# Two-layer trunk with feed-forward blocks, a hybrid sequence mixer and gated projections

A Trainium2 kernel in Tile, and a series of changes to it. Each change is traced through the code, then its result is given.

The hidden state stays in SBUF as `hT`, and weight tiles other than `lw`, most of them loaded through tag `wr` (three slots), are split into a high and a low part, so that each product with them takes three matmuls, as in `mm3`. `ffn` computes its gate and up products, except for the first pair when `plain` is set, by a seven-product block scheme whose raw tiles are `raw1`, `raw2` and `raw3`, with groups placed on the `gh`, `wh` and `sh` tags. `ffn` is a generator: `mixer` and `ple` advance it as `ahead`, so that its first weights are loaded and split while the earlier block still finishes. The PE runs in program order under `tc.manual_schedule`, and so do the Scalar and Vector engines inside `ffn`'s `with tc.manual_schedule(engines=inner)`; elsewhere the other engines are ordered by tracked reads and writes of tiles, and slots of a tag are handed out in the order of first writes.

## The inputs

The reference program's inputs, by name, type and shape:

~~~text
x: float32 [1, 512, 1024]
p: float32 [2, 1, 512, 256]
ffn1_norm: float32 [2, 1024]
ffn1_w_gate: float32 [2, 1024, 2816]
ffn1_w_up: float32 [2, 1024, 2816]
ffn1_w_down: float32 [2, 2816, 1024]
mix_norm: float32 [2, 1024]
w_in: float32 [2, 1024, 2312]
lru_conv_w: float32 [2, 4, 256]
lru_conv_b: float32 [2, 256]
lru_w_a: float32 [2, 4, 64, 64]
lru_b_a: float32 [2, 256]
lru_w_x: float32 [2, 4, 64, 64]
lru_b_x: float32 [2, 256]
lru_lambda: float32 [2, 256]
attn_sinks: float32 [2, 8]
rel_bias: float32 [32, 8]
dn_conv_w: float32 [2, 4, 768]
dn_a_log: float32 [2, 4]
dn_dt_bias: float32 [2, 4]
dn_norm: float32 [2, 64]
w_out: float32 [2, 1024, 1024]
ffn2_norm: float32 [2, 1024]
ffn2_w_gate: float32 [2, 1024, 2816]
ffn2_w_up: float32 [2, 1024, 2816]
ffn2_w_down: float32 [2, 2816, 1024]
ple_norm: float32 [2, 1024]
ple_w_gate: float32 [2, 1024, 1024]
ple_w_proj: float32 [2, 256, 1024]
final_norm: float32 [1024]
~~~

## The kernel

This version passes the check below. Parts that the changes do not touch are left out, as marked.

~~~python
from contextlib import ExitStack
import numpy as np
import concourse.bass as bass
import concourse.tile as tile
from concourse import mybir
from concourse._compat import with_exitstack
F32 = mybir.dt.float32
F32R = mybir.dt.float32r
BF16 = mybir.dt.bfloat16
I32 = mybir.dt.int32
U32 = mybir.dt.uint32
AF = mybir.ActivationFunctionType
ALU = mybir.AluOpType
PSUM = bass.MemoryType.PSUM
L = 2
S = 512
D = 1024
KD = 8
F = 2816
NF = 22
NT = 4
EPS = 1e-6
NEG = -1.0e30
C_F1, C_MX, C_F2, C_PL = 0, 8, 16, 24
C_LCW, C_LCB, C_LBA, C_LBX, C_LAM = 32, 40, 42, 44, 46
C_DCW = 48
C_DTB, C_ALG, C_SNK, C_DNN = 72, 76, 80, 88
NPAR = 152
ORDER = 'x0 x1 q0 c0 q1 k0 w0 q2 c1 l0 g1 q3 b0 g0 w1 w2 r0 o0 b1 w3 r1 a2 b2 h1 w4 p2 a3 r2 b3 w5 p3 a4 b4 r3 s1 w6 p4 a5 r4 b5 w7 h0 p5 a6 b6 r5 b7 a7 p6 r6 p7 r7 s0'.split()
GAPS = [5.0, 2.5, 1, 4.0, 0, 5.5, 6.5, 9.0, 3.5, 3.0, 2.0, 3.5, 1, 0, 1.0, 1.0, 0.5, 0, 0.5, 0.5, 0, 3.0, 3.5, 0.5, 2.5, 0, 1.5, 1.0, 1.5, 0, 1, 0.5, 0, 5.5]
OPT = {'pta': 'V', 'ptb': 'A', 'es': 'VAAG', 'uw': 'A', 'pn': 'A', 'bt': 'VA', 'sx': 'V', 'g2': 'G', 'wlo': 'GGVGVGVGG'}
AT0 = (-1, 2)
AT1 = (7, 11)
NP = NF // 2
ROUNDS = ((0, 5), (5, 11))
NX = 4
NT28 = 28
K_ID, K_ONE, K_TRI, K_BLK, K_HLF, K_LVL, K_D16, K_B16, K_M16 = 0, 128, 256, 384, 512, 768, 1024, 1040, 1048
NCON = 1050
ALL = slice(0, S)
H = S // 2
HALVES = [slice(0, H), slice(H, S)]
PAIRED = (0, 4, 1, 5, 2, 6, 3, 7)
@with_exitstack
def trunk(ctx: ExitStack, tc: tile.TileContext, a):
    nc = tc.nc
    V, A, G, T = nc.vector, nc.scalar, nc.gpsimd, nc.tensor
    con = ctx.enter_context(tc.tile_pool(name="con", bufs=1))
    per = ctx.enter_context(tc.tile_pool(name="per", bufs=1))
    wrp = ctx.enter_context(tc.tile_pool(name="wrp", bufs=3))
    whp = ctx.enter_context(tc.tile_pool(name="whp", bufs=2))
    banks = ctx.enter_context(tc.tile_pool(name="banks", bufs=8, space=PSUM))
    def bank(shape, name):
        return banks.tile(shape, F32, tag="b", name=name)
    ctx.enter_context(tc.manual_schedule(engines={mybir.EngineType.PE}))
    cst = con.tile([128, NCON], F32, name="cst")
    par = con.tile([128, L, NPAR], F32, name="par")
    fin = con.tile([128, KD], F32, name="fin")
    hT = per.tile([128, KD, S], F32, name="hT")
# ... lines 60 to 62 left out
    ones_r = con.tile([128, 128], F32R, name="ones_r")
    def load_x(ks):
        for k in ks:
            nc.sync.dma_start(out=hT[:, k, :], in_=a["x"][:, k, :])
# ... lines 67 to 74 left out
    warm = con.tile([128, 128], BF16, name="warm")
# ... lines 76 to 80 left out
    def bc(ap, shape):
        return ap.to_broadcast(shape)
    def weight(src, k, n, via=None, raw=None):
        if raw is None:
            raw = wrp.tile([128, k, n], F32, tag="wr", name="wr")
            nc.sync.dma_start(out=raw, in_=src)
        hi = whp.tile([128, k, n], F32R, tag="wh", name="wh")
        lo = whp.tile([128, k, n], F32R, tag="wl", name="wl")
        with tc.high_priority():
            A.activation(out=hi, in_=raw, func=AF.Copy)
            (via or V).tensor_tensor(out=lo, in0=raw, in1=hi.bitcast(F32), op=ALU.subtract)
        return hi, lo
    def split(x, hi, lo):
        A.activation(out=hi, in_=x, func=AF.Copy)
        V.tensor_tensor(out=lo, in0=x, in1=hi.bitcast(F32), op=ALU.subtract)
    def copy(eng, out, in_, scale=1.0):
        if eng == "A":
            A.activation(out=out, in_=in_, func=AF.Copy, scale=scale)
        else:
# ... lines 100 to 102 left out
            else:
                e.tensor_scalar(out=out, in0=in_, scalar1=scale, scalar2=None, op0=ALU.mult)
    def eng(c):
        return V if c == "V" else G
    def mm3(out, wh, wl, xh, xl, start, stop):
        T.matmul(out=out, lhsT=wh, rhs=xh, start=start, stop=False)
        T.matmul(out=out, lhsT=wh, rhs=xl, start=False, stop=False)
        T.matmul(out=out, lhsT=wl, rhs=xh, start=False, stop=stop)
    def rsqrt(v, n, pool, tag):
        y = pool.tile([128, n], F32, tag=tag + "y", name=tag + "y")
        b = pool.tile([128, n], F32, tag=tag + "b", name=tag + "b")
        yi = pool.tile([128, n], I32, tag=tag + "i", name=tag + "i")
# ... lines 115 to 127 left out
    def log1p(z, n, pool, tag):
        s = pool.tile([128, n], F32, tag=tag + "s", name=tag + "s")
        q = pool.tile([128, n], F32, tag=tag + "q", name=tag + "q")
        r = pool.tile([128, n], F32, tag=tag + "r", name=tag + "r")
# ... lines 132 to 140 left out
    def softplus(x, n, pool, tag):
        z = pool.tile([128, n], F32, tag=tag + "z", name=tag + "z")
        m = pool.tile([128, n], F32, tag=tag + "m", name=tag + "m")
# ... lines 144 to 149 left out
    def place(n, dtype=F32R):
        return per.tile([128, S], dtype, tag=f"T{n}", name=f"T{n}")
    def wide(n):
        return per.tile([128, 2, S], F32R, tag=f"X{n}", name=f"X{n}")
    def operand():
        x = [wide(k) for k in range(KD)]
        return [t[:, 0, :] for t in x], [t[:, 1, :] for t in x]
    class Combined:
        def __init__(self):
            self.t = {}
        def at(self, part, n):
            i = NT28 // 2 * part + n
            if i not in self.t:
                self.t[i] = place(i)
            return self.t[i]
        def __call__(self, part, name, q):
            if name == "B11":
                return self.at(part, 12 + q // 2)[:, H * (q % 2):H * (q % 2) + H]
            n, c = {"B22": (0, 0), "B21": (0, H), "T3": (1, 0), "t2": (1, H), "t1": (2, 0), "T4": (2, H)}[name]
            return self.at(part, 3 * q + n)[:, c:c + H]
        def both(self, part, n, q):
            return self.at(part, 3 * q + n)
    class Norm:
        def __init__(self, gain, combined):
            self.gain = gain
            self.acc = per.tile([128, S], F32, tag="acc", name="acc")
            self.x = None
            if combined:
                self.x = Combined()
                self.raw = {}
                self.neg = per.tile([128, KD], F32, tag="neg", name="neg")
                V.tensor_scalar(out=self.neg, in0=gain, scalar1=-1.0, scalar2=None, op0=ALU.mult)
        def take_operand(self):
            if not self.x:
                self.xh, self.xl = operand()
        def gained(self, k, cs, hi, lo):
            h, gk = hT[:, k, cs], self.gain[:, k:k + 1]
            A.activation(out=hi, in_=h, func=AF.Copy, scale=gk)
            V.scalar_tensor_tensor(out=lo, in0=h, scalar=gk, in1=hi.bitcast(F32), op0=ALU.mult, op1=ALU.subtract)
        def split(self, k, t512, cs=ALL):
            if not self.x:
                self.gained(k, cs, self.xh[k][:, cs], self.xl[k][:, cs])
            elif k < 4:
                if cs.stop == S:
                    self.plain(k, cs)
                    self.upper(k, t512)
            else:
                self.plain(k, cs)
                self.lower(k - 4, cs)
# ... lines 199 to 237 left out
        def add(self, k, t512):
            if k == 0:
                self.take_operand()
            self.split(k, t512)
            self.square(k, t512)
        def sums(self, t512, cs=ALL):
# ... lines 244 to 248 left out
            v = per.tile([128, NT], F32, tag="nv", name="nv")
            V.tensor_scalar(out=v[:, 0:n], in0=ps[:, 0:n, 0], scalar1=1.0 / D, scalar2=EPS, op0=ALU.mult, op1=ALU.add)
            self.rc = rsqrt(v[:, 0:n], n, per, "n")
            rh = per.tile([128, NT], F32R, tag="rh", name="rh")[:, 0:n]
            rl = per.tile([128, NT], F32R, tag="rl", name="rl")[:, 0:n]
# ... lines 254 to 265 left out
        def rows(self, cs=ALL):
# ... lines 267 to 269 left out
            self.rb = per.tile([128, S], F32, tag="rb", name="rb")[:, cs]
            A.activation(out=self.rb, in_=self.pr, func=AF.Copy)
            return self.rb
    def ffn(l, which, at=AT1):
        with ExitStack() as es:
            fp = es.enter_context(tc.tile_pool(name="ffn", bufs=1, reuse_waits="tile"))
            turn = iter(range(1 << 20))
            rows = []
            def t512(name, dtype=F32):
                if dtype == F32:
                    return ft.tile([128, S], dtype, tag=("cg", "cu")[next(turn) % 2], name=name)
                if not rows:
                    t = ft.tile([128, 2, S], dtype, tag="th", name=name)
# ... lines 283 to 285 left out
            def group(k, n):
                i = next(groups) % 5
                if i > 2:
                    return [whp.tile([128, k, n], F32R, tag=t, name=t) for t in ("wh", "wl")]
                return [fp.tile([128, k, n], F32R, tag=t, name=t, bufs=3) for t in ("gh", "gl")]
            def halfgroup():
                return [fp.tile([128, 4, 128], F32R, tag=t, name=t, bufs=2) for t in ("sh", "sl")]
            def loaded(src, k):
                raw = wrp.tile([128, k, 128], F32, tag="wr", name="wr")
                nc.sync.dma_start(out=raw, in_=src)
                return raw
            def grouped(raw, k):
                w = group(k, 128)
                split(raw, *w)
                return w
            def load(u):
                j, m = units[u]
                src = a[f"{m}{which}"][l, j]
                if u not in raw1:
                    raw1[u] = loaded(src[:, 0:8], 8)
                    if u:
                        raw3[u] = wrp.tile([128, 8, 128], F32, tag="wr", name="wr")
                    else:
                        raw3[u] = fp.tile([128, 8, 128], F32, tag="r2", name="r3", bufs=3)
                    nc.sync.dma_start(out=raw3[u][:, 0:4], in_=src[:, 12:16])
            def load2(u):
                if u < len(units) and u not in raw2:
                    j, m = units[u]
                    src = a[f"{m}{which}"][l, j]
                    r2 = raw2[u] = fp.tile([128, 8, 128], F32, tag="r2", name="r2", bufs=3)
                    nc.sync.dma_start(out=r2, in_=src[:, 4:12])
                    G.dma_start(out=r2.rearrange("p k n -> p (k n)"), in_=src[:, 8:16].rearrange("p k n -> p (k n)"),
                                accum_op=ALU.add)
            class Weights:
                def __init__(self, u):
                    self.r = raw1[u], raw2[u], raw3[u]
                    self.d = None
                    self.w = {}
                    self.g = {}
                def __getitem__(self, n):
                    return self.w[n]
                def room(self, n):
                    self.g[n] = halfgroup() if n == "d" else group(8, 128)
                def of(self, n):
                    r1, r2, r3 = self.r
                    return {"a": (r1, "A12", "A11"), "b": (r2, "S3", "S1"), "c": (r3, "A22", "S2"), "d": (self.d, "S4")}[n]
                def hi(self, n):
                    A.activation(out=self.g[n][0], in_=self.of(n)[0], func=AF.Copy)
                def lo(self, n):
                    raw, *names = self.of(n)
                    g = self.g[n]
                    V.tensor_tensor(out=g[1], in0=raw, in1=g[0].bitcast(F32), op=ALU.subtract)
                    for i, name in enumerate(names):
                        self.w[name] = [t[:, 4 * i:4 * i + 4] for t in g]
                def s2(self):
                    r1, r2, r3 = self.r
                    V.tensor_tensor(out=r3[:, 4:8], in0=r2[:, 4:8], in1=r1[:, 4:8], op=ALU.add)
                def s4(self, r=1):
                    r1, r2, r3 = self.r
                    self.d = self.r[r][:, 0:4]
                    V.tensor_tensor(out=self.d, in0=r3[:, 4:8], in1=r1[:, 0:4], op=ALU.add)
                def part(self, n):
                    self.room(n)
                    self.hi(n)
                    self.lo(n)
# ... lines 351 to 357 left out
            def product(ps, w, wn, xn, start, stop, qs=range(4)):
                (wh, wl), more = w[wn], not (start and stop)
                for q in qs:
                    xh, xl = x(0, xn, q), x(1, xn, q)
                    for i, (l_, r_) in enumerate(((wh, xh), (wh, xl), (wl, xh))):
                        T.matmul(out=ps, lhsT=l_[:, q, :], rhs=r_, start=start and q == 0 and i == 0,
                                 stop=stop and q == 3 and i == 2, skip_group_check=more)
            count = iter(range(1 << 20))
            def taken():
                n = next(count)
                if n == at[0]:
                    norm.sums(t512)
                if n == at[1]:
                    norm.rows()
            class Gating:
                def __init__(self, cg, cu, hilo):
                    self.cg, self.cu, self.hilo = cg, cu, hilo
                def scale(self):
                    rb = norm.rb.unsqueeze(1).to_broadcast([128, 2, S])
                    V.tensor_tensor(out=self.cg, in0=self.cg, in1=rb, op=ALU.mult)
                    self.th = ft.tile([128, 2, S], F32, tag="th", name="th")
                def tanh(self, i):
                    A.activation(out=self.th[:, i, :], in_=self.cg[:, i, :], func=AF.Tanh, scale=0.5 - i)
                def silu(self):
                    V.scalar_tensor_tensor(out=self.th, in0=self.th, scalar=1.0, in1=self.cg, op0=ALU.add, op1=ALU.mult)
                def mult(self):
                    V.tensor_tensor(out=self.th, in0=self.th, in1=self.cu, op=ALU.mult)
                    self.out = self.hilo()
                def hi(self):
                    A.activation(out=self.out[0], in_=self.th, func=AF.Copy)
                def lo(self):
                    V.tensor_tensor(out=self.out[1], in0=self.th, in1=self.out[0].bitcast(F32), op=ALU.subtract)
            class PlainGating(Gating):
                def __init__(self, ps, hilo):
                    self.ps, self.hilo = ps, hilo
                def scale(self):
                    self.cg = ft.tile([128, 2, S], F32, tag="cu", name="gs")
                    for i in range(2):
                        V.tensor_tensor(out=self.cg[:, i, :], in0=self.ps["g", i], in1=norm.rb, op=ALU.mult)
                    self.th = ft.tile([128, 2, S], F32, tag="th", name="th")
                def tanh(self, i):
                    A.activation(out=self.th[:, i, :], in_=self.cg[:, i, :], func=AF.Tanh, scale=0.5)
                def mult(self):
                    for i in range(2):
                        V.tensor_tensor(out=self.th[:, i, :], in0=self.th[:, i, :], in1=self.ps["u", i], op=ALU.mult)
                    self.out = self.hilo()
            class Unit:
                def __init__(self, j, m, w):
                    self.j, self.m, self.w = j, m, w
                    self.X, self.Y = bank([128, 2, H], "p" + m), bank([128, 2, H], "q" + m)
                def p(self, n, qs=range(4)):
                    ps, wn, xn, start, stop = {
                        1: (self.X[:, 1], "A11", "B11", True, False), 2: (self.X[:, 0], "A12", "B21", True, True),
                        3: (self.Y[:, 0], "S4", "B22", True, True), 7: (self.Y[:, 1], "S3", "T3", True, False),
                        6: (self.X[:, 1], "S2", "t2", False, False), 4: (self.Y[:, 1], "A22", "T4", False, True),
                        5: (self.X[:, 1], "S1", "t1", False, True)}[n]
                    product(ps, self.w, wn, xn, start, stop, qs)
                def c11(self):
                    self.c = ft.tile([128, 2, S], F32, tag="c" + self.m, name="c" + self.m)
                    c11 = self.c[:, 0, H:S]
                    A.activation(out=c11, in_=self.X[:, 0], func=AF.Copy)
                    V.tensor_tensor(out=c11, in0=c11, in1=self.X[:, 1], op=ALU.add)
                def p37(self):
                    self.ys = ft.tile([128, 2, H], F32, tag="ys", name="ys", bufs=2)
                    A.activation(out=self.ys, in_=self.Y, func=AF.Copy)
                def p16(self):
                    self.e = ft.tile([128, H], F32, tag="e", name="e")
                    A.activation(out=self.e, in_=self.X[:, 1], func=AF.Copy)
                def c21(self):
                    V.tensor_tensor(out=self.c[:, 1, H:S], in0=self.e, in1=self.Y[:, 1], op=ALU.add)
                def c12(self):
                    V.tensor_tensor(out=self.c[:, :, 0:H], in0=self.X[:, 1].unsqueeze(1).to_broadcast([128, 2, H]),
                                    in1=self.ys, op=ALU.add)
            hidden = {}
            def place_hidden(r, j):
                i = j - ROUNDS[r][0]
                hidden[j] = [wide(2 * i), wide(2 * i + 1)] if i < NX else hs[i - NX]
                return hidden[j]
            def down(pd, w, ws, fs, start, stop):
                for i, f in zip(ws, fs):
                    h, l_ = (t[:, f % 2, :] for t in hidden[f // 2])
                    mm3(pd, w[0][:, i, :], w[1][:, i, :], h, l_, start and f == fs[0], stop and f == fs[-1])
            def residual(d, pd):
                dt = ft.tile([128, S], F32, tag="ys", name="dt", bufs=2)
                V.scalar_tensor_tensor(out=dt, in0=pd, scalar=0.25, in1=norm.rb, op0=ALU.mult, op1=ALU.mult)
                V.tensor_tensor(out=hT[:, d, :], in0=hT[:, d, :], in1=dt, op=ALU.add)
            units = [(j, m) for j in range(NP) for m in "gu"]
            raw1, raw2, raw3 = {}, {}, {}
            pipe = {}
            def into(r, j):
                return lambda: place_hidden(r, j)
# ... lines 449 to 451 left out
            if plain:
                raws = {}
                for m in "gu":
                    yield
                    for b in (0, 8):
                        raws[m, b] = loaded(a[f"{m}{which}"][l, 0][:, b:b + 8], 8)
                yield
                firsts = {k: grouped(raw, 8) for k, raw in raws.items()}
                load(2)
                load2(2)
            else:
                load2(0)
                load2(1)
                yield
                load(0)
                w = pipe[0] = Weights(0)
                w.part("a")
                yield
                w.s2()
                w.s4(0)
                w.part("d")
                yield
                load(1)
                w = pipe[1] = Weights(1)
                w.part("a")
            yield
            norm, gain = yield
            x = norm.x
            ft = es.enter_context(tc.tile_pool(name="fft", bufs=1, reuse_waits="tile"))
            hs = [[ft.tile([128, 2, S], F32R, name=f"h{i}{c}") for c in "hl"] for i in range(2)]
            def first_pair():
                load(2)
                g, up = [Unit(*units[u], pipe.pop(u)) for u in us[0:2]]
                for qs in (range(3), range(3, 4)):
                    for unit in (g, up):
                        unit.p(2, qs)
                for i in range(2):
                    taken()
                g.p(1)
                taken()
                g.w.part("b")
                load2(2)
                g.c11()
                g.w.part("c")
                up.p(1)
# ... lines 497 to 513 left out
                g.p(4)
                taken()
                g.c21()
                w = pipe[2] = Weights(2)
                w.part("a")
                up.p(7)
                taken()
# ... lines 521 to 568 left out
            for r, (j0, j1) in enumerate(ROUNDS):
                us = list(range(2 * j0, 2 * j1))
                t0 = (0, 10)[r]
                def chunk(d):
                    if d not in made:
                        made[d] = grouped(loaded(src[l, d][:, t0:t0 + 8, :], 8), 8)
                    return made[d]
                made = {}
                with tc.manual_schedule(engines=inner):
# ... lines 578 to 581 left out
                    for u in us:
# ... lines 583 to 590 left out
                        if u + 1 < 2 * j1:
                            w = pipe[u + 1] = Weights(u + 1)
                            w.room("a")
                            w.room("b")
                            w.hi("b")
                        else:
                            raws = [loaded(src[l, d][:, t0:t0 + 8, :], 8) for d in range(2)]
                        unit.p(2)
                        if unit.m == "g" and last:
                            if not pair:
                                pair = Gating(gate.c, last.c, into(r, last.j))
                                pair.scale()
                                pair.tanh(0)
                                pair.tanh(1)
                            pair.silu()
                        if unit.m == "u" and pair:
                            pair.lo()
                            pair = None
# ... lines 609 to 611 left out
                        else:
                            made[0] = grouped(raws[0], 8)
                        unit.p(1)
                        unit.c11()
# ... lines 616 to 627 left out
                        else:
                            made[1] = grouped(raws[1], 8)
                        unit.p(3)
                        if pair and not last:
# ... lines 632 to 637 left out
                        if pair:
                            if not last:
                                pair.scale()
                                pair.tanh(0)
                                pair.tanh(1)
                                pair.silu()
                            pair.mult()
                        if unit.m == "u" and u + 1 < 2 * j1:
                            pair = Gating(gate.c, unit.c, into(r, unit.j))
                            pair.scale()
                        if w:
                            w.lo("c")
                        unit.p(6)
                        if unit.m == "u" and pair:
                            pair.tanh(0)
                        unit.p16()
                        if unit.m == "u" and pair:
                            pair.tanh(1)
                        if unit.m == "g" and pair:
                            pair.hi()
                        unit.p(4)
# ... lines 659 to 663 left out
                    last.c12()
                    pair = Gating(gate.c, last.c, into(r, last.j))
                    pair.scale()
                    pair.tanh(0)
                    pair.tanh(1)
                    pair.silu()
                    pair.mult()
                    pair.hi()
                    pair.lo()
                if r == 0:
                    ends = {}
                    def end(d):
                        e = d // 2
                        if e not in ends:
                            raw = wrp.tile([128, 4, 128], F32, tag="wr", name="wr")
                            for i in range(2):
                                nc.sync.dma_start(out=raw[:, 2 * i:2 * i + 2, :], in_=src[l, 2 * e + i][:, 8:10, :])
                            ends[e] = halfgroup()
                            split(raw, *ends[e])
                        i = 2 * (d % 2)
                        down(pds[d], ends[e], (i, i + 1), (8, 9), False, True)
# ... lines 685 to 706 left out
            for d in range(0, KD, 2):
                raw = wrp.tile([128, KD, 128], F32, tag="wr", name="wr")
# ... lines 709 to 718 left out
    def mixer(l, norm, gain, ahead):
        xh, xl = norm.xh, norm.xl
        pl = par[:, l, :]
        with ExitStack() as es:
            dp = es.enter_context(tc.tile_pool(name="dp", bufs=14, side="right", reuse_waits="tile"))
            left = ExitStack()
            tp = left.enter_context(tc.tile_pool(name="tp", bufs=1, reuse_waits="tile"))
            lp = left.enter_context(tc.tile_pool(name="lp", bufs=1, reuse_waits="tile"))
            ap_ = left.enter_context(tc.tile_pool(name="ap", bufs=1, reuse_waits="tile"))
            spare = iter(range(16, NT28))
            def d2(shape, name):
                return dp.tile(shape, F32, tag="d", name=name)
            def d5(name, dtype=F32):
                return dp.tile([128, S], dtype, tag="d", name=name)
            def tiled(t, shape):
                c = "abcd"[:len(shape)]
                return t.rearrange(f"p ({' '.join(c)}) -> p {' '.join(c)}", **dict(zip(c, shape)))
            class Pair:
                def __init__(self, shape, name):
                    self.t = [tiled(place(next(spare), F32), [2] + shape) for i in range(2)]
                def __getitem__(self, t):
                    return self.t[t // 2][:, t % 2]
            def small(name, n=16, **kw):
                return tp.tile([128, n], F32, tag=name, name=name, **kw)
            def proj(i):
                wh, wl = weight(a["wi"][l, i], KD, 128, via=eng(OPT['wlo'][i - 6]) if i > 5 else None)
                ps = bank([128, S], "pp")
                for k in range(KD):
                    mm3(ps, wh[:, k, :], wl[:, k, :], xh[k], xl[k], k == 0, k == KD - 1)
                    yield 0.64
                return ps
            def conv_in(ps, xs):
                V.memset(xs[:, 0:3], 0.0)
                V.tensor_tensor(out=xs[:, 3:], in0=ps, in1=rb, op=ALU.mult)
                return xs
            def conv(xs, y, w, bias=None):
                if bias is None:
                    A.activation(out=y, in_=xs[:, 0:S], func=AF.Copy, scale=w[:, 0:1])
                else:
                    A.activation(out=y, in_=xs[:, 0:S], func=AF.Identity, scale=w[:, 0:1], bias=bias)
# ... lines 759 to 769 left out
            def lt_(name, i):
                return place({"xr": 1, "r": 3}[name] + i, F32)
            xr, lr, ltm, lo_, prs = {}, {}, {}, {}, {}
            def pair(name, i):
                if name not in prs:
                    prs[name] = lp.tile([128, 2, 3 + S], F32, tag="tm" if name == "tm" else "xs", name=name)
                return prs[name][:, i, 0:S]
            def lru_conv(i, lx):
                xr[i] = lt_("xr", i)
                conv(lx, xr[i], pl[:, C_LCW + 4 * i:C_LCW + 4 * i + 4], pl[:, C_LCB + i:C_LCB + i + 1])
# ... lines 780 to 812 left out
            def att_weights(qa, ka, bia, n, g):
# ... lines 814 to 816 left out
                e = ap_.tile([128, 4, 256], F32, tag="e", name="e", bufs=2)
# ... lines 818 to 854 left out
            def att_values(n, g, b, pT, po):
                for kv in range(2):
                    r0 = 64 * kv
                    T.matmul(out=po[r0:r0 + 64, 256 * g:256 * g + 256], lhsT=vat[:, n - b, r0:r0 + 64],
                             rhs=pT[:, 256 * kv:256 * kv + 256], start=(b == 1 or n == 0), stop=(b == 0))
            def others():
                bia = ap_.tile([128, 8, 256], F32, tag="bia", name="bia")
                nc.sync.dma_start(out=bia, in_=a["bias"])
                lg, lx, qa, ka, e, po, pT = {}, {}, {}, {}, {}, {}, {}
                def gate(i):
                    ps = yield from proj(13 + i)
                    lg[i] = place(5 + i, F32)
                    V.tensor_tensor(out=lg[i], in0=ps, in1=rb, op=ALU.mult)
                def query(i):
                    ps = yield from proj(6 + i)
                    qa[i] = place(7 + i, F32)
                    V.scalar_tensor_tensor(out=qa[i], in0=ps, scalar=0.125, in1=rb, op0=ALU.mult, op1=ALU.mult)
                def weigh(u):
                    e[u] = yield from att_weights(qa, ka[0], bia, u // 2, u % 2)
# ... lines 874 to 922 left out
            def fill(us):
                while us > 0:
                    c = next(fill_, None)
                    if c is None:
                        return
                    us -= c
            s2 = []
            kq = tp.tile([128, 2, 2, S], F32, tag="kq", name="kq")
# ... lines 931 to 974 left out
            ss = tp.tile([128, NT, 2, 2, 2], F32, name="ss")
            V.tensor_scalar(out=ss.rearrange("p t c s h -> p t (c s) h"), in0=pss, scalar1=4.0 * EPS, scalar2=None,
                            op0=ALU.add)
            ba = tp.tile([128, NT, 8], F32, name="ba")
            for t in range(NT):
                A.activation(out=ba[:, t, :], in_=ptm[t][:, 384:392], func=AF.Copy, scale=rc[:, t:t + 1])
            def v3(x):
                return x.rearrange("p (t h) -> p t h", t=NT)
# ... lines 983 to 991 left out
            def hc(x):
                return x.rearrange("p (t h c) -> p t h c", t=NT, h=2)
# ... lines 994 to 1001 left out
            gh = tp.tile([128, 16], F32R, name="gh")
            gl_ = tp.tile([128, 16], F32R, name="gl_")
# ... lines 1004 to 1009 left out
            qr = tp.tile([128, NT, 2, 2], F32, name="qr")
# ... lines 1011 to 1032 left out
            lw = lp.tile([128, 2, 2, 128], F32, name="lw")
            nc.sync.dma_start(out=lw, in_=a["lw"][l])
            LTA = tp.tile([128, NT, 4, 128], F32, name="LTA")
            LT = [LTA[:, t] for t in range(NT)]
# ... lines 1037 to 1041 left out
            def masked(t):
                tg[t] = [dp.tile([128, 4, 128], F32R, tag="d", name="tg") for x in range(2)]
# ... lines 1044 to 1047 left out
            def chunk(t):
                tsl = slice(t * 128, (t + 1) * 128)
                R = bank([128, 4, 128], name="R")
# ... lines 1051 to 1059 left out
                DT = d2([128, 4, 128], "DT")
# ... lines 1061 to 1068 left out
                for hh in range(2):
                    rs = slice(64 * hh, 64 * hh + 64)
                    A.activation(out=er[rs].rearrange("p (c i) -> p c i", c=2), in_=R[rs, 2 * hh:2 * hh + 2, :],
                                 func=AF.Exp)
                G.tensor_tensor(out=qg[t], in0=kq[:, :, 1, tsl], in1=er.rearrange("p (c i) -> p c i", c=2),
# ... lines 1074 to 1078 left out
                                    in1=DT[:, 2 * hh:2 * hh + 2, :], op=ALU.mult)
                aT[t] = DT
                kv = ktm[t].rearrange("p c (h d) -> p h c d", h=2)
                G.tensor_tensor(out=vk[t][:, :, 64:128].rearrange("p (h c) d -> p h c d", h=2), in0=kv,
                                in1=eg[:, 4 * t:4 * t + 4].rearrange("p (h c) -> p h c", h=2).unsqueeze(3)
                                .to_broadcast([128, 2, 2, 64]), op=ALU.mult)
                G.tensor_tensor(out=kd[t].rearrange("p c (h d) -> p h c d", h=2), in0=kv,
                                in1=cd[:, 4 * t:4 * t + 4].rearrange("p (h c) -> p h c", h=2).unsqueeze(3)
                                .to_broadcast([128, 2, 2, 64]), op=ALU.mult)
            fill(next(gaps, 0))
            masked(0)
# ... lines 1090 to 1092 left out
            for i, m in enumerate((K_TRI, K_BLK, K_HLF, K_HLF + 128)):
                T.matmul(out=pc[:, i, :], lhsT=cst[:, m:m + 128], rhs=g, start=True, stop=True)
            gc = small("gc")
            V.tensor_copy(out=gc, in_=pc[:, 0, :])
# ... lines 1097 to 1102 left out
            egl = tp.tile([128, 2, 16], F32, name="egl")
# ... lines 1104 to 1109 left out
            for p in range(2):
# ... lines 1111 to 1114 left out
                for i in range(2):
                    t = 2 * p + i
                    V.tensor_tensor(out=vk[t][:, :, 0:64].rearrange("p (h c) e -> p h c e", h=2),
                                    in0=pv[:, i].rearrange("p c (h e) -> p h c e", h=2),
                                    in1=vr[:, 4 * t:4 * t + 4].rearrange("p (h c) -> p h c", h=2).unsqueeze(3)
                                    .to_broadcast([128, 2, 2, 64]), op=ALU.mult)
                fill(next(gaps, 0))
            TM, TT = [], []
            l32 = d2([128, 16, 32], "l32")
            for q in range(4):
                rs = slice(32 * q, 32 * q + 32)
                V.transpose(out=l32[rs].rearrange("p u j -> p (u j)"),
                            in_=LTA[rs].rearrange("p t h i -> p (t h) i")[:, :, 32 * q:32 * q + 32])
            l16 = small("er", 256).rearrange("p (u j) -> p u j", u=16)
            V.tensor_scalar(out=l16, in0=l32[:, :, 0:16], scalar1=cst[:, K_M16:K_M16 + 1], scalar2=None, op0=ALU.mult)
            V.scalar_tensor_tensor(out=l16, in0=l32[:, :, 16:32], scalar=cst[:, K_M16 + 1:K_M16 + 2], in1=l16,
                                   op0=ALU.mult, op1=ALU.add)
            x16 = small("x16", 256).rearrange("p (u j) -> p u j", u=16)
            G.tensor_copy(out=x16, in_=cst[:, K_D16:K_D16 + 16].unsqueeze(1).to_broadcast([128, 16, 16]))
            for i in range(15, 0, -1):
                row = small("row", 256, bufs=2)[:, 0:16 * i].rearrange("p (u j) -> p u j", u=16)
                V.stream_shuffle(out=row, in_=l16[:, :, 0:i], mask=[16 * (q // 16) + i for q in range(32)])
                V.tensor_tensor(out=row, in0=row, in1=x16[:, :, i:i + 1].to_broadcast([128, 16, i]), op=ALU.mult)
                V.tensor_tensor(out=x16[:, :, 0:i], in0=x16[:, :, 0:i], in1=row, op=ALU.subtract)
            for t in range(NT):
                if t == 0:
                    TMA = tp.tile([128, NT, 4, 128], F32, tag="kq", name="TMA")
                tm = TMA[:, t]
                V.tensor_tensor(out=tm.rearrange("p h (b j) -> p h b j", b=8),
                                in0=x16[:, 4 * t:4 * t + 4, :].unsqueeze(2).to_broadcast([128, 4, 8, 16]),
                                in1=cst[:, K_B16:K_B16 + 8].unsqueeze(1).unsqueeze(3).to_broadcast([128, 4, 8, 16]),
                                op=ALU.mult)
                ti = d2([128, 4, 128], "TT")
# ... lines 1148 to 1182 left out
            st = lp.tile([128, 2, 3 + S], F32, tag="tm", name="Sb")
# ... lines 1184 to 1190 left out
            def products(t):
                pu = bank([128, 4, 128], "pu")
                for c in range(2):
                    for hh in range(2):
                        h = 2 * hh + c
                        T.matmul(out=pu[:, 2 * c + hh, :], lhsT=TT[t][:, h, :], rhs=vk[t][:, h, :],
                                 start=True, stop=True)
                uw[t] = (lt_("xr", t) if t < 2 else pair("uw", t - 2)).rearrange("p (s a e) -> p s a e", s=2, a=4)
                copy(OPT["uw"], uw[t], pu.rearrange("p a (s e) -> p s a e", s=2))
            def steps(t):
                u = uw[t][:, 0].rearrange("p (c h) e -> p c (h e)", c=2)
                w = uw[t][:, 1].rearrange("p (c h) e -> p c (h e)", c=2)
                ei = small("row", 256, bufs=2).rearrange("p (s c e) -> p s c e", c=2, s=2)
                for hh in range(2):
                    rs = slice(64 * hh, 64 * hh + 64)
                    G.tensor_tensor(out=ei[rs], in0=ident[rs, rs].unsqueeze(1).unsqueeze(1).to_broadcast([64, 2, 2, 64]),
                                    in1=egl[rs, :, 4 * t + 2 * hh:4 * t + 2 * hh + 2].unsqueeze(3).to_broadcast([64, 2, 2, 64]), op=ALU.mult)
                used = [[cc for cc in range(2) if x <= 2 * t + cc < 7] for x in (1, 0)]
                pab = [bank([128, 2, 2, 128], "pab") for cc in used[1]]
                for c in range(2):
                    for x in range(2):
                        for cc in used[x]:
                            sl = slice(64 * cc, 64 * cc + 64)
                            T.matmul(out=pab[cc][:, x, c, :], lhsT=(kd[t], w)[1 - x][sl, c, :],
                                     rhs=(kd[t], u)[x][sl, c, :], start=True, stop=True)
                for cc in range(2):
                    for hh in range(2):
                        rs = slice(64 * hh, 64 * hh + 64)
                        if cc in used[0]:
                            V.tensor_tensor(out=AB[t][rs, 2 * cc:2 * cc + 2, rs], in0=ei[rs, cc],
# ... lines 1221 to 1284 left out
            part = {}
            def out_mm(d, ks, w):
                if d not in part:
                    part[d] = bank([128, S], "pwo")
                for i, k in enumerate(ks):
                    mm3(part[d], w[0][:, i, :], w[1][:, i, :], yh[k], yl[k], k == 0, k == KD - 1)
            def early(d):
                out_mm(d, range(6), weight(a["wo"][l, d][:, 0:6, :], 6, 128))
# ... lines 1293 to 1295 left out
            raw = wrp.tile([128, KD, 128], F32, tag="wr", name="wr")
            for d in range(4):
                nc.sync.dma_start(out=raw[:, 2 * d:2 * d + 2, :], in_=a["wo"][l, PAIRED[d]][:, 6:8, :])
            ends = weight(None, KD, 128, raw=raw)
            early(o[2])
            for c in range(2):
                py = bank([128, S], "py")
                for t in range(NT):
                    T.transpose(out=py[:, t * 128:(t + 1) * 128],
                                in_=oo[t // 2][:, t % 2, 2 * c:2 * c + 2, :].rearrange("p h e -> p (h e)"), identity=ident)
                split(py, yh[6 + c], yl[6 + c])
            early(o[3])
            raws = {}
            for n, d in enumerate(o):
                if n + 1 in range(4, KD):
                    raws[n + 1] = wrp.tile([128, KD, 128], F32, tag="wr", name="wr")
                    nc.sync.dma_start(out=raws[n + 1], in_=a["wo"][l, o[n + 1]])
                if n == 6:
                    next(ahead)
                if d in part:
                    out_mm(d, range(6, KD), [w[:, 2 * n:2 * n + 2, :] for w in ends])
                else:
                    out_mm(d, range(KD), weight(None, KD, 128, raw=raws[n]))
                V.tensor_tensor(out=hT[:, d, :], in0=hT[:, d, :], in1=part[d], op=ALU.add)
                nxt.add(d, d5)
                if n in (3, 4):
                    next(ahead)
        return nxt
    def ple(l, norm, gain, ahead):
        xh, xl = norm.xh, norm.xl
        if ahead:
            next(ahead)
        p = [[place(2 * k + i) for i in range(2)] for k in range(2)]
        pt = wrp.tile([128, 2, S], F32, tag="wr", name="pt")
        nc.sync.dma_start(out=pt, in_=a["p"][l])
        for k in range(2):
            split(pt[:, k, :], *p[k])
        with tc.tile_pool(name="ple", bufs=2, side="right", reuse_waits="tile") as pp:
            def t512(name, dtype=F32):
                return pp.tile([128, S], dtype, tag=name, name=name)
# ... lines 1336 to 1349 left out
            def product(d, w, cs, mid=None):
                ps = bank([128, S], "ppg")[:, cs]
                for k in range(KD):
                    if mid and k == 4:
                        mid()
                    mm3(ps, w[0][:, k, :], w[1][:, k, :], xh[k][:, cs], xl[k][:, cs], k == 0, k == KD - 1)
                gs = pp.tile([128, S], F32, tag="gs", name="gs")[:, cs]
                V.tensor_tensor(out=gs, in0=ps, in1=rb[:, cs], op=ALU.mult)
                A.activation(out=gs, in_=gs, func=AF.Tanh, scale=0.5)
                V.scalar_tensor_tensor(out=gs, in0=gs, scalar=1.0, in1=pj[d][:, cs], op0=ALU.add, op1=ALU.mult)
                V.tensor_tensor(out=hT[:, d, cs], in0=hT[:, d, cs], in1=gs, op=ALU.add)
                nxt.square(d, t512, cs)
                if gain is None:
                    A.activation(out=hT[:, d, cs], in_=hT[:, d, cs], func=AF.Copy, scale=fin[:, d:d + 1])
            last = KD - (2 if gain is None else 1)
            for d in (range(last) if gain is None else PAIRED[:last]):
                product(d, weight(a["pg"][l, d], KD, 128), ALL)
                if gain is not None:
                    nxt.split(d, t512)
                    if d in PAIRED[3:5]:
                        next(ahead)
            ws = [weight(a["pg"][l, d], KD, 128) for d in range(last, KD)]
            if gain is not None:
                next(ahead)
                for cs in HALVES:
                    with tc.high_priority():
                        product(last, ws[0], cs)
                        nxt.split(last, t512, cs)
                return nxt
            def out(cs, pr, rb, n):
                for k in range(0, KD, 2):
                    o = pp.tile([128, 2, S // 2], F32, tag="o", name="o", bufs=8)
# ... lines 1382 to 1400 left out
    def t512(n):
        return per.tile([128, S], F32, tag=f"X{4 + next(turn) % 4}", name=n)
# ... lines 1403 to 1457 left out
def layout(i):
    i = {k: np.asarray(v) for k, v in i.items()}
    def cols(v):
        return v.reshape(-1, 128).T
# ... lines 1462 to 1476 left out
    LX, LG, AQ, AK, AV, DQ, DK, DV, DZ, DB, DA = 0, 256, 512, 1024, 1152, 1280, 1536, 1792, 2048, 2304, 2308
    h = np.arange(64)
    def dn(base, c):
        return np.concatenate([base + 64 * c + h, base + 64 * (c + 2) + h])
# ... lines 1481 to 1518 left out
def kernel(**inputs):
# ... lines 1520 to 1524 left out
    for n, v in arrays.items():
        feed[f"in_{n}_dram"] = v
        aps[n] = nc.dram_tensor(f"in_{n}_dram", v.shape, mybir.dt.from_np(v.dtype), kind="ExternalInput").ap()
    aps["out"] = nc.dram_tensor("out_0_dram", (128, KD, S), F32, kind="ExternalOutput").ap()
# ... lines 1529 to 1534 left out
~~~

## The check

Each version is built for the chip and then run in the instruction-level simulator with its race detector on. The run must end, and the outputs must be finite and agree with the reference within bounds. A version can fail by a data race (a PSUM bank conflict among them), a semaphore race, a deadlock, NaN or inf, wrong values, a read of memory that it has not written, or a refusal by the build. The simulator fills memory that was never written with NaN and refuses most reads of bytes that still belong to an earlier tile. Tile gives a tile its slot at its first write; tiles of one tag take their slots in the order in which the code first writes them, while other ready work may be reordered; a deadlock over slots is found when the kernel is built.

## Change 1, to the kernel above

~~~diff
--- before.py
+++ after.py
@@ -1305,20 +1305,14 @@
                                 in_=oo[t // 2][:, t % 2, 2 * c:2 * c + 2, :].rearrange("p h e -> p (h e)"), identity=ident)
                 split(py, yh[6 + c], yl[6 + c])
             early(o[3])
-            raws = {}
             for n, d in enumerate(o):
-                if n + 1 in range(4, KD):
-                    raws[n + 1] = wrp.tile([128, KD, 128], F32, tag="wr", name="wr")
-                    nc.sync.dma_start(out=raws[n + 1], in_=a["wo"][l, o[n + 1]])
-                if n == 6:
-                    next(ahead)
                 if d in part:
                     out_mm(d, range(6, KD), [w[:, 2 * n:2 * n + 2, :] for w in ends])
                 else:
-                    out_mm(d, range(KD), weight(None, KD, 128, raw=raws[n]))
+                    out_mm(d, range(KD), weight(a["wo"][l, d], KD, 128))
                 V.tensor_tensor(out=hT[:, d, :], in0=hT[:, d, :], in1=part[d], op=ALU.add)
                 nxt.add(d, d5)
-                if n in (3, 4):
+                if n in (4, 5, 6):
                     next(ahead)
         return nxt
     def ple(l, norm, gain, ahead):
~~~

In the output loop of `mixer` each weight tile is now loaded inside `weight` when used, without the `raws` prefetch, and `ahead` is advanced after iterations 4, 5 and 6. Two things are to be checked: whether the three `wr` slots free up for every tile in the new order of first writes, and whether `ahead` stands at the same yield when `mixer` returns.

The prefetch served only `n + 1 in range(4, KD)`, so the first four outputs are in `part` and use `ends`; four loop weights remain. The heaviest case for `wr` is when the three advances are `load(0)`, unit 0's part "d" and `load(1)`. First writes then run: weight 4, `raw1[0]`, weight 5, weight 6, `raw1[1]`, `raw3[1]`, weight 7. A weight's raw tile is free once `hi` and `lo` in `weight` have read it. `raw1[0]` is last read by part "d", one advance after its load, and `raw3[0]` sits on `r2`. Only `raw1[1]` and `raw3[1]` stay held, two of three slots, so weight 7 has the third.

The old loop advanced `ahead` after n = 3, after n = 4 and at the top of n = 6: three times. `if n in (4, 5, 6):` is also three, and the steps keep the generator's own order. `a["wo"][l, d]` with d = o[n] is the slice `raws[n]` held. `ahead` stands at the same yield when `mixer` returns.

Verdict: it passes the check.

Result: the version passed the check.

## Change 2, on top of change 1

~~~diff
--- before.py
+++ after.py
@@ -303,10 +303,7 @@
                 src = a[f"{m}{which}"][l, j]
                 if u not in raw1:
                     raw1[u] = loaded(src[:, 0:8], 8)
-                    if u:
-                        raw3[u] = wrp.tile([128, 8, 128], F32, tag="wr", name="wr")
-                    else:
-                        raw3[u] = fp.tile([128, 8, 128], F32, tag="r2", name="r3", bufs=3)
+                    raw3[u] = wrp.tile([128, 8, 128], F32, tag="wr", name="wr")
                     nc.sync.dma_start(out=raw3[u][:, 0:4], in_=src[:, 12:16])
             def load2(u):
                 if u < len(units) and u not in raw2:
@@ -460,20 +457,18 @@
                 load(2)
                 load2(2)
             else:
-                load2(0)
-                load2(1)
+                for u in range(3):
+                    load2(u)
                 yield
-                load(0)
-                w = pipe[0] = Weights(0)
-                w.part("a")
-                yield
+                for u in range(2):
+                    load(u)
+                    w = pipe[u] = Weights(u)
+                    w.part("a")
+                    yield
+                w = pipe[0]
                 w.s2()
                 w.s4(0)
                 w.part("d")
-                yield
-                load(1)
-                w = pipe[1] = Weights(1)
-                w.part("a")
             yield
             norm, gain = yield
             x = norm.x
@@ -487,10 +482,10 @@
                         unit.p(2, qs)
                 for i in range(2):
                     taken()
+                w = pipe[2] = Weights(2)
                 g.p(1)
                 taken()
                 g.w.part("b")
-                load2(2)
                 g.c11()
                 g.w.part("c")
                 up.p(1)
@@ -514,7 +509,6 @@
                 g.p(4)
                 taken()
                 g.c21()
-                w = pipe[2] = Weights(2)
                 w.part("a")
                 up.p(7)
                 taken()
@@ -1360,11 +1354,10 @@
                 product(d, weight(a["pg"][l, d], KD, 128), ALL)
                 if gain is not None:
                     nxt.split(d, t512)
-                    if d in PAIRED[3:5]:
+                    if d in PAIRED[2:5]:
                         next(ahead)
             ws = [weight(a["pg"][l, d], KD, 128) for d in range(last, KD)]
             if gain is not None:
-                next(ahead)
                 for cs in HALVES:
                     with tc.high_priority():
                         product(last, ws[0], cs)
~~~

`raw3[0]` moves to the `wr` tag, the prelude loads units 0 and 1 before unit 0's `s2` and `s4`, `load2(2)` and `Weights(2)` come earlier, and `ple` advances `ahead` sooner. Two things are to be checked: whether `Weights(2)` finds all three raw tiles registered, and whether `ple`'s remaining weights get `wr` slots beside `raw1` and `raw3` of units 0 and 1.

A `Weights` object reads `raw1[u], raw2[u], raw3[u]`. For u = 2 the prelude's `range(3)` fills `raw2[2]`, and `load(2)` at the head of `first_pair` fills the other two, both above the new `w = pipe[2] = Weights(2)`. All three are registered.

The steps after `load2` are now `load(0)`, `load(1)`, then unit 0's `s2`, `s4` and "d". Part "d" frees `raw1[0]`, but `raw3[0]` waits for `g.w.part("c")`, and `raw1[1]` and `raw3[1]` wait for unit 1's parts beyond "a". These three hold all three `wr` slots. In `ple` the weight of `PAIRED[4]` comes next; in `mixer`, which advances after n = 4, 5 and 6, it is the weight of n = 6, at `nc.sync.dma_start(out=raw, in_=src)`.

That weight waits for a slot. Part "c" is the fourth group, so it takes `wh`, first written behind the stalled weight's `wh`. Unit 1's groups need a `wh` behind that, or a `gh` freed by first-pair matmuls, which the PE runs after the stalled weight's. Its part "d" has a free `sh`, but it is written after `g.w.part("c")`, and under `tc.manual_schedule(engines=inner)` the Scalar and Vector engines keep that order. No slot returns: deadlock.

Verdict: it deadlocks.

Result: the version deadlocked.

~~~text
DeadlockException: Deadlock detected!
Tile neg_9784 (needed by I-9785, InstTensorScalarPtr from kernel.py::181) is waiting for a slot of tag 'neg' (without tag= or offset=, a tile's tag is its name) of pool 'per' (bufs=1); all of that tag's slots are held by neg_5666.
Tile wr_5991 (needed by I-5992, InstDMACopy from kernel.py::86) is waiting for a slot of tag 'wr' (without tag= or offset=, a tile's tag is its name) of pool 'wrp' (bufs=3); all of that tag's slots are held by wr_5929, wr_5983, wr_5985.
Tile r2_6369 (needed by I-6370, InstDMACopy from kernel.py::313) is waiting for a slot of tag 'r2' (without tag= or offset=, a tile's tag is its name) of pool 'ffn' (bufs=3); all of that tag's slots are held by r2_5659, r2_5662, r2_6366.
[cut]
~~~

## Change 3, to the kernel above

~~~diff
--- before.py
+++ after.py
@@ -460,20 +460,18 @@
                 load(2)
                 load2(2)
             else:
-                load2(0)
-                load2(1)
+                for u in range(3):
+                    load2(u)
                 yield
-                load(0)
-                w = pipe[0] = Weights(0)
-                w.part("a")
-                yield
+                for u in range(2):
+                    load(u)
+                    w = pipe[u] = Weights(u)
+                    w.part("a")
+                    yield
+                w = pipe[0]
                 w.s2()
                 w.s4(0)
                 w.part("d")
-                yield
-                load(1)
-                w = pipe[1] = Weights(1)
-                w.part("a")
             yield
             norm, gain = yield
             x = norm.x
~~~

The `ffn` prelude now issues `load2` for units 0 to 2 first, then loads units 0 and 1, and only then runs unit 0's `s2`, `s4` and part "d". Two things are to be checked: whether `raw3[0]` gets one of the three `r2` slots without waiting on its own readers, and whether later weights get `wr` slots beside `raw1[0]`, `raw1[1]` and `raw3[1]`.

Tag `r2` has `bufs=3`. The prelude's first step now writes `raw2[0]`, `raw2[1]` and `raw2[2]`, which fill it. `load(0)` then creates `raw3[0]` under the same tag, so its DMA from `src[:, 12:16]` waits for one of those three. `raw2[0]` is read by unit 0's `s2`, and that instruction writes `r3[:, 4:8]`, the waiting tile itself: `raw2[0]` cannot be released before `raw3[0]` has its slot. `raw2[1]` and `raw2[2]` are read by part "b" of units 1 and 2, written after `g.w.part("c")`. Part "c" reads `raw3[0]`, and the groups after it need `wh` slots behind its own or `gh` slots freed by first-pair matmuls, which the PE does not reach, as the `wr` slots show. The circle is closed.

The `wr` slots follow. `raw1[0]` is read by `s2` and `s4`, both stuck behind `raw3[0]`; `load(1)` puts `raw1[1]` and `raw3[1]` in the other two, held for unit 1's later parts. The next `raws[n + 1]` load in `mixer` finds no slot, its `out_mm` never issues, and the PE never reaches the first pair. The build stops in a deadlock.

Verdict: it deadlocks.

Result: the version deadlocked.

~~~text
DeadlockException: Deadlock detected!
Tile neg_9784 (needed by I-9785, InstTensorScalarPtr from kernel.py::181) is waiting for a slot of tag 'neg' (without tag= or offset=, a tile's tag is its name) of pool 'per' (bufs=1); all of that tag's slots are held by neg_5666.
Tile r3_5883 (needed by I-5884, InstDMACopy from kernel.py::310) is waiting for a slot of tag 'r2' of pool 'ffn' (bufs=3); all of that tag's slots are held by r2_5656, r2_5659, r2_5662.
Tile wr_5945 (needed by I-5946, InstDMACopy from kernel.py::1310) is waiting for a slot of tag 'wr' (without tag= or offset=, a tile's tag is its name) of pool 'wrp' (bufs=3); all of that tag's slots are held by wr_5881, wr_5937, wr_5939.
If the tiles on a line above must be live at the same time, raise bufs= for their tag or give some of them another tag.
[cut]
~~~

## Change 4, to the kernel above

~~~diff
--- before.py
+++ after.py
@@ -376,12 +376,12 @@
                     rb = norm.rb.unsqueeze(1).to_broadcast([128, 2, S])
                     V.tensor_tensor(out=self.cg, in0=self.cg, in1=rb, op=ALU.mult)
                     self.th = ft.tile([128, 2, S], F32, tag="th", name="th")
-                def tanh(self, i):
-                    A.activation(out=self.th[:, i, :], in_=self.cg[:, i, :], func=AF.Tanh, scale=0.5 - i)
-                def silu(self):
-                    V.scalar_tensor_tensor(out=self.th, in0=self.th, scalar=1.0, in1=self.cg, op0=ALU.add, op1=ALU.mult)
+                def silu(self, i):
+                    A.activation(out=self.th[:, i, :], in_=self.cg[:, i, :], func=AF.Silu, scale=1.0 - 2 * i)
                 def mult(self):
-                    V.tensor_tensor(out=self.th, in0=self.th, in1=self.cu, op=ALU.mult)
+                    V.tensor_tensor(out=self.th[:, 0, :], in0=self.th[:, 0, :], in1=self.cu[:, 0, :], op=ALU.mult)
+                    V.scalar_tensor_tensor(out=self.th[:, 1, :], in0=self.th[:, 1, :], scalar=-1.0, in1=self.cu[:, 1, :],
+                                           op0=ALU.mult, op1=ALU.mult)
                     self.out = self.hilo()
                 def hi(self):
                     A.activation(out=self.out[0], in_=self.th, func=AF.Copy)
@@ -395,8 +395,8 @@
                     for i in range(2):
                         V.tensor_tensor(out=self.cg[:, i, :], in0=self.ps["g", i], in1=norm.rb, op=ALU.mult)
                     self.th = ft.tile([128, 2, S], F32, tag="th", name="th")
-                def tanh(self, i):
-                    A.activation(out=self.th[:, i, :], in_=self.cg[:, i, :], func=AF.Tanh, scale=0.5)
+                def silu(self, i):
+                    A.activation(out=self.th[:, i, :], in_=self.cg[:, i, :], func=AF.Silu)
                 def mult(self):
                     for i in range(2):
                         V.tensor_tensor(out=self.th[:, i, :], in0=self.th[:, i, :], in1=self.ps["u", i], op=ALU.mult)
@@ -439,7 +439,7 @@
                     mm3(pd, w[0][:, i, :], w[1][:, i, :], h, l_, start and f == fs[0], stop and f == fs[-1])
             def residual(d, pd):
                 dt = ft.tile([128, S], F32, tag="ys", name="dt", bufs=2)
-                V.scalar_tensor_tensor(out=dt, in0=pd, scalar=0.25, in1=norm.rb, op0=ALU.mult, op1=ALU.mult)
+                V.scalar_tensor_tensor(out=dt, in0=pd, scalar=0.5, in1=norm.rb, op0=ALU.mult, op1=ALU.mult)
                 V.tensor_tensor(out=hT[:, d, :], in0=hT[:, d, :], in1=dt, op=ALU.add)
             units = [(j, m) for j in range(NP) for m in "gu"]
             raw1, raw2, raw3 = {}, {}, {}
@@ -600,9 +600,8 @@
                             if not pair:
                                 pair = Gating(gate.c, last.c, into(r, last.j))
                                 pair.scale()
-                                pair.tanh(0)
-                                pair.tanh(1)
-                            pair.silu()
+                                pair.silu(0)
+                                pair.silu(1)
                         if unit.m == "u" and pair:
                             pair.lo()
                             pair = None
@@ -638,9 +637,8 @@
                         if pair:
                             if not last:
                                 pair.scale()
-                                pair.tanh(0)
-                                pair.tanh(1)
-                                pair.silu()
+                                pair.silu(0)
+                                pair.silu(1)
                             pair.mult()
                         if unit.m == "u" and u + 1 < 2 * j1:
                             pair = Gating(gate.c, unit.c, into(r, unit.j))
@@ -649,10 +647,10 @@
                             w.lo("c")
                         unit.p(6)
                         if unit.m == "u" and pair:
-                            pair.tanh(0)
+                            pair.silu(0)
                         unit.p16()
                         if unit.m == "u" and pair:
-                            pair.tanh(1)
+                            pair.silu(1)
                         if unit.m == "g" and pair:
                             pair.hi()
                         unit.p(4)
@@ -664,9 +662,8 @@
                     last.c12()
                     pair = Gating(gate.c, last.c, into(r, last.j))
                     pair.scale()
-                    pair.tanh(0)
-                    pair.tanh(1)
-                    pair.silu()
+                    pair.silu(0)
+                    pair.silu(1)
                     pair.mult()
                     pair.hi()
                     pair.lo()
@@ -741,7 +738,7 @@
             def small(name, n=16, **kw):
                 return tp.tile([128, n], F32, tag=name, name=name, **kw)
             def proj(i):
-                wh, wl = weight(a["wi"][l, i], KD, 128, via=eng(OPT['wlo'][i - 6]) if i > 5 else None)
+                wh, wl = weight(a["wi"][l, i], KD, 128)
                 ps = bank([128, S], "pp")
                 for k in range(KD):
                     mm3(ps, wh[:, k, :], wl[:, k, :], xh[k], xl[k], k == 0, k == KD - 1)
~~~

The gating computes `AF.Silu` directly instead of building it from `AF.Tanh`, with `mult` and `residual` rescaled, and `proj` always subtracts on the Vector engine. Two things are to be checked: whether sign and scale of `th` times `cu` match `residual`'s 0.5 in `Gating` and `PlainGating`, and whether every path runs a supported `silu(0)` and `silu(1)` before `mult`.

The old half 0 was (tanh(c/2) + 1)·c, which is 2·silu(c). The old half 1 was (tanh(-c/2) + 1)·c, which is -2·silu(-c). The new scale `1.0 - 2 * i` is 1 and -1, giving silu(c) and silu(-c), and the `scalar=-1.0` in `mult` restores the sign of half 1. Both halves are exactly half their former value. `PlainGating` had scale 0.5 on both halves, 2·silu; its new `silu` is silu with the same `mult`, again half. `residual` goes from 0.25 to 0.5 and cancels the factor for both classes.

A pair made on a "u" unit gets `scale`, `silu(0)` after `unit.p(6)` and `silu(1)` after `unit.p16()`, and `mult` comes on the next "g" unit, where dropping the old combining call leaves nothing undone. With `not pair`, with `not last` and after the loop, both calls come before `mult`. The Trainium skill's "ScalarE: Activation LUTs" lists `Silu` among the functions. In `proj`, `via` is None, so `(via or V)` computes the same subtraction on full 128-partition tiles. The outputs keep their values up to rounding and the activation's own error.

Verdict: it passes the check.

Result: the version passed the check.

## Change 5, to the kernel above

~~~diff
--- before.py
+++ after.py
@@ -1079,10 +1079,10 @@
                                     in1=DT[:, 2 * hh:2 * hh + 2, :], op=ALU.mult)
                 aT[t] = DT
                 kv = ktm[t].rearrange("p c (h d) -> p h c d", h=2)
-                G.tensor_tensor(out=vk[t][:, :, 64:128].rearrange("p (h c) d -> p h c d", h=2), in0=kv,
+                V.tensor_tensor(out=vk[t][:, :, 64:128].rearrange("p (h c) d -> p h c d", h=2), in0=kv,
                                 in1=eg[:, 4 * t:4 * t + 4].rearrange("p (h c) -> p h c", h=2).unsqueeze(3)
                                 .to_broadcast([128, 2, 2, 64]), op=ALU.mult)
-                G.tensor_tensor(out=kd[t].rearrange("p c (h d) -> p h c d", h=2), in0=kv,
+                V.tensor_tensor(out=kd[t].rearrange("p c (h d) -> p h c d", h=2), in0=kv,
                                 in1=cd[:, 4 * t:4 * t + 4].rearrange("p (h c) -> p h c", h=2).unsqueeze(3)
                                 .to_broadcast([128, 2, 2, 64]), op=ALU.mult)
             fill(next(gaps, 0))
@@ -1130,7 +1130,7 @@
             V.scalar_tensor_tensor(out=l16, in0=l32[:, :, 16:32], scalar=cst[:, K_M16 + 1:K_M16 + 2], in1=l16,
                                    op0=ALU.mult, op1=ALU.add)
             x16 = small("x16", 256).rearrange("p (u j) -> p u j", u=16)
-            G.tensor_copy(out=x16, in_=cst[:, K_D16:K_D16 + 16].unsqueeze(1).to_broadcast([128, 16, 16]))
+            A.activation(func=AF.Copy, out=x16, in_=cst[:, K_D16:K_D16 + 16].unsqueeze(1).to_broadcast([128, 16, 16]))
             for i in range(15, 0, -1):
                 row = small("row", 256, bufs=2)[:, 0:16 * i].rearrange("p (u j) -> p u j", u=16)
                 V.stream_shuffle(out=row, in_=l16[:, :, 0:i], mask=[16 * (q // 16) + i for q in range(32)])
@@ -1203,7 +1203,7 @@
                 ei = small("row", 256, bufs=2).rearrange("p (s c e) -> p s c e", c=2, s=2)
                 for hh in range(2):
                     rs = slice(64 * hh, 64 * hh + 64)
-                    G.tensor_tensor(out=ei[rs], in0=ident[rs, rs].unsqueeze(1).unsqueeze(1).to_broadcast([64, 2, 2, 64]),
+                    V.tensor_tensor(out=ei[rs], in0=ident[rs, rs].unsqueeze(1).unsqueeze(1).to_broadcast([64, 2, 2, 64]),
                                     in1=egl[rs, :, 4 * t + 2 * hh:4 * t + 2 * hh + 2].unsqueeze(3).to_broadcast([64, 2, 2, 64]), op=ALU.mult)
                 used = [[cc for cc in range(2) if x <= 2 * t + cc < 7] for x in (1, 0)]
                 pab = [bank([128, 2, 2, 128], "pab") for cc in used[1]]
~~~

The products into `vk`, `kd` and `ei` move from GpSimd to the Vector engine, and the broadcast copy into `x16` moves to the Scalar engine. Two things are to be checked: whether the two SBUF inputs of each moved `tensor_tensor` start in the same quadrant, and whether every reader of `x16`, `vk`, `kd` and `ei` still waits for its writer on the new engine.

`kv` is multiplied by operands broadcast to `[128, 2, 2, 64]`, so both inputs cover 128 partitions and start at 0. For `ei` both inputs are cut by the same `rs`, starting at 0 or 64 together. GpSimd read them before, so all lie in SBUF. The Trainium skill's "VectorE: DVE Perf Modes" ties the hang to an instruction whose two SBUF inputs start in different quadrants; none of these does. The lower half of `vk` is already a Vector product with the same four-dimensional broadcast.

`x16` is written on Scalar and read by the Vector loop under `for i in range(15, 0, -1):`; `vk` and `kd` are written on Vector and read by PE matmuls in `products` and `steps`. Dependencies come from tile accesses, whatever engine issues them, so each reader has its wait. `ei` is now written and read on Vector; that pair is a tracked read-after-write too. `ei` keeps tag `row` with `bufs=2` and its place in the order of first writes, and its slot is freed by the reads at `in0=ei[rs, cc]`. Nothing loses its order.

Verdict: it passes the check.

Result: the version passed the check.

## Change 6, to the kernel above

~~~diff
--- before.py
+++ after.py
@@ -303,10 +303,7 @@
                 src = a[f"{m}{which}"][l, j]
                 if u not in raw1:
                     raw1[u] = loaded(src[:, 0:8], 8)
-                    if u:
-                        raw3[u] = wrp.tile([128, 8, 128], F32, tag="wr", name="wr")
-                    else:
-                        raw3[u] = fp.tile([128, 8, 128], F32, tag="r2", name="r3", bufs=3)
+                    raw3[u] = wrp.tile([128, 8, 128], F32, tag="wr", name="wr")
                     nc.sync.dma_start(out=raw3[u][:, 0:4], in_=src[:, 12:16])
             def load2(u):
                 if u < len(units) and u not in raw2:
~~~

`raw3[0]` is now allocated from `wrp` under tag `wr`, as for every other unit, instead of from `fp` under tag `r2`. Two things are to be checked: whether the three `wr` slots hold `raw3[0]` until part "c" while later `wr` tiles still get theirs, and whether the `r2` ring serves `raw2` in order without that tile.

In `mixer` the first writes under `wr` now run: `raws[4]`, `raw1[0]`, `raw3[0]`, `raws[5]`, `raws[6]`, `raws[7]`, `raw1[1]`, `raw3[1]`. `raw3[0]` keeps one slot until `g.w.part("c")`. `raw1[0]` is freed by unit 0's part "d", a step that needs no later weight, and each `raws` tile by its split in `weight`, so two slots serve weights 5 to 7. `load(1)` then fills both, but `raws[7]` was loaded above the `next(ahead)` at `n == 6`: no weight is left to ask for a slot. In `ple` the last advance likewise stands after `ws`. Part "c" needs only `raw3[0]` and a `wh` behind weights that already have their raw tiles, so it runs and frees a slot for `raw1[2]` of `load(2)`; `raw3[2]` waits for unit 1's parts, as before.

Under `r2` the order becomes `raw2[0]`, `raw2[1]`, then `raw2[2]` from `load2(2)`, which takes the third slot at once. `s2` reads `raw2[0]` and writes `raw3[0]`, which has its own slot under the other tag; part "b" is the remaining reader. No tile waits on its own reader.

Verdict: it passes the check.

Result: the version passed the check.

## Change 7, to the kernel above

~~~diff
--- before.py
+++ after.py
@@ -1366,11 +1366,10 @@
                 product(d, weight(a["pg"][l, d], KD, 128), ALL)
                 if gain is not None:
                     nxt.split(d, t512)
-                    if d in PAIRED[3:5]:
+                    if d in PAIRED[2:5]:
                         next(ahead)
             ws = [weight(a["pg"][l, d], KD, 128) for d in range(last, KD)]
             if gain is not None:
-                next(ahead)
                 for cs in HALVES:
                     with tc.high_priority():
                         product(last, ws[0], cs)
~~~

In `ple`, `ahead` is advanced after three products, `PAIRED[2:5]`, instead of after two products and once more after `ws` is loaded. Two things are to be checked: whether the remaining `pg` weights can still get a `wr` slot while `raw1[1]` and `raw3[1]` are held, and whether `ahead` is advanced equally often, with each step's inputs loaded by then.

`PAIRED[2:5]` is 1, 5, 2, so the advances follow the third, fourth and fifth products. `if ahead:` has already run the step with `load2(0)` and `load2(1)`. The first writes under `wr` become: weight of product three, `raw1[0]`, the next two weights, `raw1[1]`, `raw3[1]`, then three more `pg` weights, two in the loop and one in `ws`. `raw3[0]` is on `r2`, and `raw1[0]` is freed by unit 0's part "d" in the second of the three steps. `raw1[1]` and `raw3[1]` hold two of three slots. The last three weights pass one after another through the third: each is free once `hi` and `lo` have read it, and their `wh` and `wl` pairs are freed by this block's own matmuls, which do not need unit 1.

The loop advanced twice before with one more call after `ws`; it now advances three times and that call is gone. The steps keep their order: `load(1)` loads `raw1[1]` and `raw3[1]` itself, and `Weights(1)` finds `raw2[1]` from the first step. `ahead` ends at the same yield.

Verdict: it passes the check.

Result: the version passed the check.
